# A change to a kernel

A Trainium2 kernel in raw Bass. Each change is traced through the code before it is run; then its result is given, and at the end why.

## The inputs

From the reference program:

~~~python
D_MODEL = 1024
BATCH = 1
SEQ = 256
DEPTH = 2
CHUNK = 64
N_MEM = 256
D_MIX = D_MODEL
D_GLA = D_MIX // 2
D_SGU = D_MIX - D_GLA
GLA_HEADS = 4
D_QK = D_GLA // 2
GLA_DK = D_QK // GLA_HEADS
GLA_DV = D_GLA // GLA_HEADS
GATE_RANK = 16
GATE_TEMP = 16.0
SGU_GROUPS = 4
SGU_BLOCK = 128
SGU_CH = D_SGU // SGU_GROUPS
XATTN_HEADS = 4
XATTN_DH = D_MODEL // XATTN_HEADS
N_EXPERTS = 16
N_EXPERT_GROUPS = 4
EXPERTS_PER_GROUP = N_EXPERTS // N_EXPERT_GROUPS
TOP_K = 2
D_EXPERT = D_MODEL // 2
DN_ALPHA = (2.0 * DEPTH) ** 0.25
DN_BETA = (8.0 * DEPTH) ** -0.25
LN_EPS = 1e-5
RMS_EPS = 1e-6
D_IN = 2 * D_QK + 2 * D_GLA + GATE_RANK + 2 * D_SGU
DEPTH_2 = 1
F32 = jnp.float32
EPS = 1e-6
PLE_DIM = 256
A_HEADS = 8
A_HEAD_DIM = 64
A_WIDTH = A_HEADS * A_HEAD_DIM
MOBA_BLOCK = 256
MOBA_TOPK = 3
MOBA_QCHUNK = 16
SSD_D_INNER = D_MODEL
SSD_HEAD_DIM = 64
SSD_HEADS = SSD_D_INNER // SSD_HEAD_DIM
SSD_GROUPS = 2
SSD_D_STATE = 128
SSD_CONV = 4
SSD_CHUNK = 256
MOE_GROUPS = 4
OFF_Q = 0
def setup_inputs(seed=0):
    out = dict(first_inputs(seed))
    for name, value in second_inputs(seed + 1).items():
        if name != "x":
            out[name + "_2"] = value
    return out
def setup_inputs(seed=0):
    import zlib
    import numpy as np
    out = dict(_drawn_inputs(seed))
    spreads = {}
    factors = {'d_skip_2': 5.133,
     'ssd_norm_g_2': 3.056,
     'ffn_norm_g_2': 2.682,
     'b_rg_2': 4.382,
     'b_re_2': 8.0,
     'final_norm_g_2': 2.857}
    for name, (base, spread) in spreads.items():
        noise = np.random.default_rng([zlib.crc32(name.encode()), seed]).standard_normal(out[name].shape)
        drawn = base * np.exp(spread * noise) if base else spread * noise
        out[name] = jnp.asarray(drawn.astype(out[name].dtype))
    for name, factor in factors.items():
        out[name] = (out[name] * factor).astype(out[name].dtype)
    return out
~~~

## The kernel

This version passes the check below. Parts that the changes do not touch are left out, as marked.

~~~python
from contextlib import ExitStack
import concourse.bass as bass
from concourse import mybir
F32 = mybir.dt.float32
F32R = mybir.dt.float32r
ACT = mybir.ActivationFunctionType
ALU = mybir.AluOpType
AX = mybir.AxisListType.X
P = 128
CHUNK_COLS = 2048
RAW = 4
UNIT = 1024
# ... lines 13 to 24 left out
def build(nc, a, out):
    DEPTH, D = a["w_in"].shape[0], a["w_in"].shape[1]
    T = a["x"].shape[1]
    TT = T // P
    KC = D // P
    NE, FF = a["w_gate"].shape[1], a["w_gate"].shape[3]
# ... lines 31 to 40 left out
    XD = D // XH
# ... lines 42 to 46 left out
    SP = D // SH
# ... lines 48 to 58 left out
    O_Q2, O_K2, O_V2, O_Z2, O_XB2 = 0, 512, 1024, 1536, 1536 + D
    O_DT2 = O_XB2 + CDIM
    O_GA2 = O_DT2 + SH
    O_GB2 = O_GA2 + D
# ... lines 63 to 95 left out
    QUAD = 4
# ... lines 97 to 111 left out
    def plan_moe(gate, up, down):
        nonlocal n_units, plain, next_slot
        moe_at.append((n_units, list(turns)))
# ... lines 115 to 182 left out
    for n in range(N_UNITS // 2):
        since = n - moe_at[expert_loads[n]][0] // 2 if n in expert_loads else 0
        slot = min(range(RAW + (since >= 4) + (since >= 8)), key=lambda k: newest[k])
        raw_slot.append(slot)
        raw_behind.append(newest[slot])
        loads_of[slot] += 1
        raw_turn.append(loads_of[slot])
        newest[slot] = n
    last_lent_unit = 2 * newest[RAW + 1] + 1
    with ExitStack() as ctx:
        def sb(name, shape, dt=F32):
            return ctx.enter_context(nc.sbuf_tensor(name, shape, dt))
        def sem(name):
            return ctx.enter_context(nc.semaphore(name))
# ... lines 197 to 203 left out
        x = sb("x_res", [P, TT, D])
        W1, W2, W3 = (sb(f"work{i}", [P, 2048]) for i in range(1, 4))
        with ExitStack() as dense_only:
            GA, GB = (dense_only.enter_context(nc.sbuf_tensor(f"gate_{k}", [P, 2048], F32)) for k in "ab")
            XB = dense_only.enter_context(nc.sbuf_tensor("xbc", [P, CB * T], F32))
            W0 = dense_only.enter_context(nc.sbuf_tensor("work0", [P, 2048], F32))
        x_first = sb("x_first", [P, KC, QUAD, 2, OWN], F32R)
        out_high, out_low = sb("out_high", [P, D], F32R), sb("out_low", [P, D], F32R)
        turner = sb("turner", [P, 3 * P + 4 * NE], F32R)
        unused = sb("unused", [P, CB * T - 2 * D - 3 * P - 4 * NE])
        picked = [sb(f"picked_{k}", [P, TT, QUAD, 2, OWN], F32R) for k in ("even", "odd")]
        norm_p = sb("norm_params", [P, 2, D])
        ident = sb("ident", [P, P])
        tri = sb("tri", [P, TT, T])
        dist = sb("dist", [P, P + T])
        later = sb("later", [P, P])
        half = sb("half", [P, 2])
        NARROW = DEPTH * RANK + 2 * NE + SH + 4
        nar_high = sb("nar_high", [P, KC, NARROW], F32R)
        nar_low = sb("nar_low", [P, KC, NARROW], F32R)
        colc = sb("colc", [P, (CONV + 1) * CB + DEPTH * SG])
        bias = sb("bias", [P, 16 + 20 + 3 * SH])
        st = sb("stats", [P, 812])
        hT = sb("hT", [P, FC, P], F32R)
        spread = sb("spread", [P, 2, 2 * P + 2 * NE], F32R)
        slot_no = sb("slot_no", [P, OWN])
        exponent = sb("exponent", [P, 8])
        ahead, countdown = sb("ahead", [P, 4, 4]), sb("countdown", [P, 4])
        pairs = sb("pairs", [P, 2, TT * 4, 4, 4])
        csT = W2[0:SH, HB * 384:HB * 384 + T]
        ps = ctx.enter_context(nc.psum_tensor("ps", [P, 2 * SLOTS, 512], F32))
        loaded = [sem(f"loaded{i}") for i in range(RAW + 2)]
        high_ready, low_ready, unit_used = sem("high_ready"), sem("low_ready"), sem("unit_used")
        filled = [sem(f"filled{i}") for i in range(SLOTS)]
        free = [sem(f"free{i}") for i in range(SLOTS)]
        x_loaded = [sem(f"x_loaded{t}") for t in range(TT)]
        names = """ident_ready small_loaded narrow_loaded norm_loaded rank_loaded mixp_loaded mem_loaded rows_loaded p_loaded
            consts_ready narrow_high narrow_ready act_chain dve_chain pool_chain turned_high normed
            soft_ready kdec_ready osq_ready vnorm_ready ymix_ready
            smax_ready exp_ready p_ready router_max router_exp moe_added
            conv_done xbc_ready dt_soft dt_ready e_ready m_ready u_ready usq_ready m2_ready
            arg_ready arg_exp mean_ready centre_ready ssq_ready var_ready rstd_ready stored picks_ready gates_ready routed tok_high tok_low residual_ready""".split()
        S = {n: sem(n) for n in names}
        (picks_made, gates_high, turner_ready, x_filled, x_packed, gu_copied, hidden_filled, silu_done, hidden_done,
         hidden_high, hidden_low, slots_filled, spread_copied, gates_copied, y_high_done, y_low_done, sums_done,
         gate_silu, hid_ready, hid_turned, hid_high, hid_low, y_added) = (
            [sem(f"{n}{m}") for m in range(DEPTH + 1)] for n in
            """picks_made gates_high turner_ready x_filled x_packed gu_copied hidden_filled silu_done hidden_done
            hidden_high hidden_low slots_filled spread_copied gates_copied y_high_done y_low_done sums_done
            gate_silu hid_ready hid_turned hid_high hid_low y_added""".split())
        def slot_ps(name):
            s = job[name][0]
            return ps[:, 2 * s:2 * s + 2, :].rearrange("p b n -> p (b n)")
        def slot_banks(name):
            s = job[name][0]
            return ps[:, 2 * s:2 * s + 2, :]
        def wait_full(eng, name):
            slot, turn = job[name]
            eng.wait_ge(filled[slot], turn + 1)
        def wait_released(eng, name):
            slot, turn = job[name]
            eng.wait_ge(free[slot], turn + 1)
        def frees(ins, name):
            ins.then_inc(free[job[name][0]], 1)
        def wait_unit_used(eng, n):
            if n in last_of_job:
                wait_full(eng, last_of_job[n])
            else:
                eng.wait_ge(unit_used, plain_before[n] + 1)
        def gate_used(m, e):
            return moe_at[m][0] + gate_at(e) + 3
        def up_used(m, e):
            return moe_at[m][0] + gate_at(e) + 7
        def down_used(m, e):
            return moe_at[m][0] + down_at(e) + 3
        def raw_tile(n):
            k = raw_slot[n]
# ... lines 281 to 285 left out
        def wait_lent(eng, n):
            m = expert_loads[n]
            if raw_slot[n] == RAW + 1:
                eng.wait_ge(S["residual_ready"], TT * (m + 1))
                eng.wait_ge(S["tok_low"], TT * (m + 1))
# ... lines 291 to 304 left out
        rows_raw = GA[0:colc.shape[1], 1888:1888 + P]
# ... lines 306 to 316 left out
        state = GA[:, 0:1024].rearrange("p (a c n) -> p a c n", a=PAIRS, c=NCH)
        soft = GA[:, 1024:1536].rearrange("p (t n) -> p t n", t=TT)
        aT = GA[0:RANK + 1, 1600:1600 + T]
# ... lines 320 to 325 left out
        summed = GA[:].rearrange("p (t n) -> p t n", t=TT)
# ... lines 327 to 332 left out
        pT = GA[:].rearrange("p (h b t) -> p h b t", h=XH, b=TT)
        silu_g = W0[:, 0:1024].rearrange("p (t n) -> p t n", t=TT)
        hid = W0[:, 1024:2048].rearrange("p (t n) -> p t n", t=TT)
        y_acc = W1[:].rearrange("p (t n) -> p t n", t=TT)
        gu_own = W2[:, 0:2 * FF]
        siluT, hidT = W2[:, 2 * FF:2 * FF + FC * OWN], W2[:, 2 * FF + FC * OWN:2 * FF + 2 * FC * OWN]
        twice = W2[:, 2 * FF + 2 * FC * OWN:2 * FF + 2 * FC * OWN + OWN]
        x_even = [v[:].rearrange("p c t -> p (c t)").rearrange("p (c e h s) -> p c e h s", c=KC // 2, e=QUAD, h=2) for v in (act_high, act_low)]
        def own_rows(e, c):
            e4 = e % QUAD
            if e // QUAD % 2 == 0:
                return x_first[:, c, e4, :, :].rearrange("p h s -> p (h s)")
            return x_even[c // (KC // 2)][:, c % (KC // 2), e4, :, :].rearrange("p h s -> p (h s)")
        def own_group(q, g):
            if q % 2 == 0:
                return x_first[:, 2 * g:2 * g + 2, :, :, :]
            c = 2 * g % (KC // 2)
            return x_even[2 * g // (KC // 2)][:, c:c + 2, :, :, :]
        x_tok = [v[:].rearrange("p c t -> p (c t)").rearrange("p (t n) -> p t n", t=TT) for v in (aux_high, aux_low)]
        gates = st[:, 512:512 + TT * NE].rearrange("p (t n) -> p t n", t=TT)
        def stat(at, *shape):
            n = 1
            for k in shape:
                n *= k
            flat = st[:, at:at + n]
            if len(shape) == 1:
                return flat
            dims = " ".join("abcd"[:len(shape)])
            return flat.rearrange(f"p ({dims}) -> p {dims}", **dict(zip("abcd", shape)))
        def minus_half(*shape):
            n = 1
            for k in shape:
                n *= k
            if len(shape) == 1:
                return exponent[:, 0:n]
# ... lines 368 to 373 stand in the diff
        o_ms, o_rs = stat(40, TT, GH), stat(48, TT, GH)
        v_bn, v_mv, v_rstd = stat(64, TT, SG, 6), stat(112, TT, SG, 2), stat(128, TT, SG, 1)
        neg_max, p_sum, p_inv = stat(136, TT, XH), stat(144, TT, XH), stat(152, TT, XH)
        e_logits, g_logits = stat(160, TT, NE), stat(192, TT, 4)
        rank, beat, top = stat(200, TT, 4, 4), stat(232, TT, 4, 4), stat(264, TT, 4, 4)
        r_max, r_sum, r_inv = stat(296, TT, 1), stat(298, TT, 1), stat(300, TT, 1)
        g_score, g_max, g_eq = stat(304, TT, 4), stat(312, TT, 1), stat(316, TT, 4)
        g_seen, g_first = stat(324, TT, 4), stat(332, TT, 4)
        probs = stat(340, TT, NE)
        g_prob, e_max, e_pick, m_sel = stat(372, TT, 4), stat(380, TT, 4), stat(388, TT, 4), stat(396, TT, 1)
        dt_in, dt_soft, dt = stat(400, TT, SH), stat(432, TT, SH), stat(464, TT, SH)
        da, cs = stat(544, TT, SH), stat(576, TT, SH)
        neg_max2, p_sum2, p_inv2 = stat(608, TT, 2), stat(612, TT, 2), stat(616, TT, 2)
        u_ms, u_rs = stat(620, TT, SGR), stat(624, TT, SGR)
        pick, at_place = stat(672, TT, NE), stat(704, TT, NE)
        slot_gate, most = stat(806, 2), stat(810, 1)
        crowded = stat(811, 1).bitcast(mybir.dt.int32)
        h_tok = W0[:].rearrange("p (t n) -> p t n", t=TT)
        q2T = W1[:, 0:1024].rearrange("p (f t) -> p f t", f=4)
        k2T = W1[:, 1024:2048].rearrange("p (f t) -> p f t", f=4)
        v2 = W2[:, 0:1024].rearrange("p (t n) -> p t n", t=TT)
        p2 = [W0[:, 1024 * k:1024 * k + 768].rearrange("p (h n) -> p h n", h=2) for k in range(2)]
        p2T = W2[:, 1024:1792].rearrange("p (h n) -> p h n", h=2)
        zs = W3[:].rearrange("p (t n) -> p t n", t=TT)
        PADW = T + CONV - 1
        pad = [(GA, GB)[k][:, 0:4 * PADW].rearrange("p (b t) -> p b t", b=4) for k in range(2)]
        xbcT = XB[:].rearrange("p (b t) -> p b t", b=CB)
        ga = GA[:].rearrange("p (t n) -> p t n", t=TT)
        gb = GB[:].rearrange("p (t n) -> p t n", t=TT)
        xs = W0[:].rearrange("p (t n) -> p t n", t=TT)
        xdt = W1[:].rearrange("p (t n) -> p t n", t=TT)
        decay2 = W2[:, 0:HB * 384].rearrange("p (h n) -> p h n", h=HB)
        cbT = XB[:, 0:768].rearrange("p (g n) -> p g n", g=SGR)
        usq = XB[:, 768:768 + 2048].rearrange("p (t n) -> p t n", t=TT)
        p_tok = norm_p[:, 1, 0:TT * PLE].rearrange("p (t n) -> p t n", t=TT)
        pp = W2[:].rearrange("p (t n) -> p t n", t=TT)
        sig = W3[:].rearrange("p (t n) -> p t n", t=TT)
        def bcast(vec, n):
            return vec.rearrange("(a n) -> a n", a=1).to_broadcast([P, n])
        norms = [(a["ln_g"][l, k], a["ln_b"][l, k]) for l in range(DEPTH) for k in range(3)]
        norms += [(a[k][0] if k != "final_norm_g_2" else a[k], None)
                  for k in ("mix_norm_g_2", "ssd_norm_g_2", "ffn_norm_g_2", "final_norm_g_2")]
        norm_need = []
        for g, b in norms:
            norm_need.append((norm_need[-1] if norm_need else 0) + (16 if b is None else 32))
        block = ctx.enter_context(nc.Block())
        @block.sync
        def _(sp):
            for t in range(TT):
                sp.dma_start(x[:, t, :], a["x"][0, t * P:t * P + P, :]).then_inc(x_loaded[t], 16)
            for n, src in enumerate(stream):
                if raw_behind[n] >= 0:
                    sp.wait_ge(low_ready, 2 * raw_behind[n] + 2)
                if n in expert_loads and raw_slot[n] >= RAW and expert_loads.get(raw_behind[n]) != expert_loads[n]:
                    wait_lent(sp, n)
                dst = raw_tile(n).rearrange("p (c n) -> p c n", c=src.shape[1])
                sp.dma_start(dst, src).then_inc(loaded[raw_slot[n]], 16)
            for t in range(TT):
                sp.wait_ge(S["normed"], TT * (len(norms) - 1) + t + 1)
                sp.dma_start(out[0, t * P:t * P + P, :], sig[:, t, :]).then_inc(S["stored"], 16)
            sp.wait_ge(S["stored"], 16 * TT)
        @block.gpsimd
        def _(pool):
            chain = Counter(pool, S["pool_chain"])
            chain.link(nc.gpsimd.memset(ident[:], 0.0))
            nc.gpsimd.affine_select(ident[:], ident[:], [[-1, P]], ALU.not_equal, 1.0, base=0, channel_multiplier=1).then_inc(S["ident_ready"], 1)
            chain.link(nc.gpsimd.memset(tri[:], 1.0))
            for t in range(TT):
                chain.link(nc.gpsimd.affine_select(tri[:, t, :], tri[:, t, :], [[1, T]], ALU.is_ge, 0.0, base=-P * t, channel_multiplier=-1))
            for t in range(TT):
                at = dist[:, 0:P] if t == 0 else dist[:, P:P + T]
                chain.link(nc.gpsimd.iota(at, [[1, P * (t + 1)]], base=-P * t, channel_multiplier=-1, allow_small_or_imprecise_dtypes=True))
                chain.link(nc.gpsimd.affine_select(at, at, [[-1, P * (t + 1)]], ALU.is_ge, NEG, base=P * t, channel_multiplier=1))
            chain.link(nc.gpsimd.memset(later[:], 1.0))
            chain.link(nc.gpsimd.affine_select(later[:], later[:], [[-1, P]], ALU.is_gt, 0.0, base=0, channel_multiplier=1))
            chain.link(nc.gpsimd.memset(later[LCH:P, 0:LCH], 0.0))
            chain.link(nc.gpsimd.memset(half[:], 0.0))
            chain.link(nc.gpsimd.memset(half[0:LCH, 0:1], 1.0))
            chain.link(nc.gpsimd.memset(half[LCH:P, 1:2], 1.0))
            chain.link(nc.gpsimd.memset(ahead[:], 1.0))
            chain.link(nc.gpsimd.affine_select(ahead[:], ahead[:], [[1, 4], [-1, 4]], ALU.is_gt, 0.0, base=0, channel_multiplier=0))
# ... lines 455 to 468 left out
            def load_small():
# ... lines 470 to 472 left out
                pool.dma_start(rows_raw[nconv + CB:nconv + CB + DEPTH * SG], a["b_s"].rearrange("l g p -> (l g) p")).then_inc(S["rows_loaded"], 16)
                for dst, vec in ((b_router, a["b_router"]), (b_re[:, 0:NE], a["b_re_2"][0]), (b_re[:, NE:NE + 4], a["b_rg_2"][0]),
                               (dt_bias, a["dt_bias_2"][0]), (neg_a, a["a_log_2"][0]), (d_skip, a["d_skip_2"][0])):
                    pool.dma_start(dst, bcast(vec, vec.shape[0])).then_inc(S["small_loaded"], 16)
            def load_mix_params(l):
                pool.dma_start(ws_raw, a["w_s"][l].rearrange("g t s -> t g s")).then_inc(S["mixp_loaded"], 16)
                for dst, vec in ((sln_g, a["sgu_ln_g"]), (sln_b, a["sgu_ln_b"]), (gn_g, a["gla_norm_g"])):
                    pool.dma_start(dst, bcast(vec[l], 512)).then_inc(S["mixp_loaded"], 16)
            roots = 0
            def root(v):
                nonlocal roots
                roots += 1
                pool.wait_ge(S["var_ready"], roots)
                nc.gpsimd.tensor_tensor(v, v, minus_half(*v.shape[1:]), ALU.pow).then_inc(S["rstd_ready"], 1)
            def load_norm(k):
                if k:
                    pool.wait_ge(S["normed"], TT * k)
                g, b = norms[k]
                pool.dma_start(norm_p[:, 0, :], bcast(g, D)).then_inc(S["norm_loaded"], 16)
                if b is not None:
                    pool.dma_start(norm_p[:, 1, :], bcast(b, D)).then_inc(S["norm_loaded"], 16)
            def load_layer(l):
                pool.dma_start(w_a2[0:RANK], a["w_a2"][l]).then_inc(S["rank_loaded"], 16)
                pool.dma_start(w_a2[RANK:RANK + 1], a["b_a"][l].rearrange("(a n) -> a n", a=1)).then_inc(S["rank_loaded"], 16)
                pool.dma_start(mem_tok, a["mem"][0].rearrange("(t p) n -> p t n", p=P)).then_inc(S["mem_loaded"], 16)
                load_mix_params(l)
            load_layer(0)
            load_small()
            load_norm(0)
            for l in range(DEPTH):
                if l:
                    pool.wait_ge(S["normed"], TT * 3 * l)
                    load_layer(l)
# ... lines 506 to 514 stand in the diff
            for t in range(TT):
                root(u_rs[:, t, :])
            load_norm(3 * DEPTH + 2)
            pool.wait_ge(S["m2_ready"], TT)
            pool.dma_start(p_tok, a["p_2"][0, 0].rearrange("(t p) n -> p t n", p=P)).then_inc(S["p_loaded"], 16)
            for t in range(TT):
                root(rstd[:, t, :])
            load_norm(3 * DEPTH + 3)
            for t in range(TT):
                root(rstd[:, t, :])
        @block.tensor
        def _(pe):
            n = 0
            def begin(name):
                slot, turn = job[name]
                if turn:
                    pe.wait_ge(free[slot], turn)
            def full(ins, name):
                ins.then_inc(filled[job[name][0]], 1)
            def three(out, hl_l, hl_r, first, last):
                (lh, ll), (rh, rl) = hl_l, hl_r
                pe.matmul(out, lh, rh, start=first, stop=False)
                pe.matmul(out, lh, rl, start=False, stop=False)
                return pe.matmul(out, ll, rh, start=False, stop=last)
            def unit_ready(n):
                pe.wait_ge(low_ready, n + 1)
            def weights(n, lo, hi):
                return w_high[:, n % SPLIT, lo:hi], w_low[:, n % SPLIT, lo:hi]
            def operand(pair, c, lo, hi):
                return pair[0][:, c, lo:hi], pair[1][:, c, lo:hi]
            MAIN, AUX = (act_high, act_low), (aux_high, aux_low)
            def high_made(*names):
                for name in names:
                    pe.wait_ge(S["turned_high"], turn_no[name])
            def dense_cols(name, src=MAIN, after_two=None, head=None):
# ... lines 550 to 562 left out
                if head is not None:
# ... lines 564 to 577 left out
                for j in range(HEAD if head is not None else 0, 4):
# ... lines 579 to 586 left out
                    if j == 1 and after_two is not None:
                        after_two()
                full(i, name)
            def dense_rows(names, chunks, src=MAIN, head=None, halves=None, tail=False, after_two=None):
# ... lines 591 to 606 left out
                if head is not None or halves is not None:
                    begun = HEAD
                    for t in range(TT):
                        high_made(halves[0] if halves is not None else head[t])
# ... lines 611 to 613 left out
                    for t in range(TT):
                        wait_released(pe, halves[0] if halves is not None else head[t])
# ... lines 616 to 621 left out
                for k in range(begun, ended):
                    unit_ready(n)
                    if halves is not None and k == chunks:
# ... lines 625 to 633 left out
                    if k == 1 and after_two is not None:
# ... lines 635 to 645 left out
            def dense_turned(name, src=MAIN, after_two=None, head=None):
# ... lines 647 to 660 left out
                if head is not None:
# ... lines 662 to 674 left out
                for j in range(HEAD if head is not None else 0, 4):
# ... lines 676 to 685 left out
                    if j == 1 and after_two is not None:
                        after_two()
            def turn_tiles(src, names, ready=None, before=0, idle=(0, 0)):
                for t, name in enumerate(names):
# ... lines 690 to 692 left out
                    if ready is not None:
# ... lines 694 to 706 left out
            def narrow_turned(name, c0, width, head=None):
                begin(name)
                dst = slot_ps(name)[0:width, 0:T]
                if head is not None:
# ... lines 711 to 714 left out
                if head is not None:
# ... lines 716 to 726 left out
            def experts(m):
# ... lines 728 to 730 left out
                pe.wait_ge(S["tok_low"], TT * (m + 1))
# ... lines 732 to 736 left out
                pe.wait_ge(S["routed"], m + 1)
# ... lines 738 to 742 left out
            def gather(m, q, g, dst):
                for c in range(2):
                    for part in range(2):
                        for t in range(TT):
                            c0 = (2 * g + c) * P
                            i = pe.matmul(dst[:, part, c * QUAD * OWN:(c + 1) * QUAD * OWN], x_tok[part][:, t, c0:c0 + P],
# ... lines 749 to 795 left out
            def experts_own(m):
# ... lines 797 to 816 left out
                def slots_turned(e):
                    chosen = [picked[e // QUAD % 2][:, t, e % QUAD, :, :].rearrange("p h s -> p (h s)") for t in range(TT)]
# ... lines 819 to 830 left out
                def add(e):
                    pe.wait_ge(spread_copied[m], e + 1)
                    for y, done in ((out_high, y_high_done), (out_low, y_low_done)):
                        pe.wait_ge(done[m], e + 1)
                        for t in range(TT):
                            for b in range(2):
                                i = pe.matmul(SUMS[t][:, b, :], spread[:, e % 2, (P + 2 * NE) * t:(P + 2 * NE) * t + P], y[:, 512 * b:512 * b + 512],
                                              start=False, stop=(e == NE - 1 and y is out_low))
                            if e == NE - 1 and y is out_low:
                                i.then_inc(sums_done[m], 1)
                pe.wait_ge(x_packed[m], GROUPS - 1)
                for e in range(NE + 2):
# ... lines 843 to 849 left out
                    if e < NE - QUAD:
                        pe.wait_ge(picks_made[m], e // QUAD + 2)
                        pe.wait_ge(x_packed[m], GROUPS + e)
                        gather(m, e // QUAD + 1, e % QUAD, YS)
# ... lines 854 to 857 left out
                    if 0 < e <= NE:
                        pe.wait_ge(hidden_low[m], e)
                        pe.wait_ge(x_packed[m], GROUPS + min(e + 1, NE - QUAD))
# ... lines 861 to 870 left out
            def sums_started(m):
                pe.wait_ge(S["residual_ready"], TT * (m + 1))
# ... lines 873 to 875 left out
            def places(name, m):
                begin(name)
                pe.wait_ge(S["picks_ready"], m + 1)
# ... lines 879 to 889 left out
            for l in range(DEPTH):
# ... lines 891 to 895 left out
                else:
                    turn_tiles(x, (L + "xT0", L + "xT1"), S["normed"], TT * (3 * l - 1), idle=(8, 0))
# ... lines 898 to 971 left out
                dense_cols(L + "xva", AUX, lambda: turn_tiles(x, (L + "x1T0", L + "x1T1"), S["normed"], TT * 3 * l))
# ... lines 973 to 1002 left out
                turn_tiles(x, (L + "x2T0", L + "x2T1"), S["normed"], TT * (3 * l + 1), idle=(2, 7))
# ... lines 1004 to 1007 left out
            turn_tiles(h_tok, ("2.xT0", "2.xT1"), S["normed"], TT * 3 * DEPTH, idle=(26, 0))
# ... lines 1009 to 1042 left out
            def sources():
# ... lines 1044 to 1050 left out
                for g in range(SGR):
                    dst = slot_banks("2.cb")[:, g, :]
                    bT, cT = xbcT[:, D // P + g, :], xbcT[:, D // P + SGR + g, :]
# ... lines 1054 to 1056 left out
                for t in range(TT):
                    begin(f"2.xs{t}")
                    for b in range(D // P):
# ... lines 1060 to 1111 left out
            turn_tiles(zs, ("2.uT0", "2.uT1"), S["normed"], TT * (3 * DEPTH + 1))
# ... lines 1113 to 1115 left out
            turn_tiles(h_tok, ("2.x1T0", "2.x1T1"), S["normed"], TT * (3 * DEPTH + 2), idle=(2, 4))
# ... lines 1117 to 1128 left out
        def _(act):
# ... lines 1130 to 1132 left out
            def split(count):
                nonlocal n
                for _ in range(count):
                    if n < N_UNITS:
                        c = n // 2
                        act.wait_ge(loaded[raw_slot[c]], 16 * raw_turn[c])
                        if n >= SPLIT:
                            wait_unit_used(act, n - SPLIT)
                        A(split_unit(n)[0], raw_unit(n), ACT.Copy).then_inc(high_ready, 1)
                    n += 1
# ... lines 1143 to 1157 left out
            def squared(src, t, **centre):
                A(junk[:, t, :], src, ACT.Square, accum_out=ssq[:, t, :], **centre).then_inc(S["ssq_ready"], 1)
            def second_of_sums(m, src, arrived):
                if arrived is not None:
# ... lines 1162 to 1165 left out
                A(neg_mean[:, 1, :], neg_mean[:, 1, :], ACT.Copy, scale=-1.0 / D).then_inc(S["mean_ready"], 1)
                act.wait_ge(S["mean_ready"], m + 1)
                squared(y_acc[:, 1, :], 1, bias=neg_mean[:, 1, :])
            def experts(m):
# ... lines 1170 to 1173 left out
                act.wait_ge(S["gates_ready"], m + 1)
# ... lines 1175 to 1181 left out
                act.wait_ge(S["routed"], m + 1)
# ... lines 1183 to 1207 left out
            def experts_own(m):
# ... lines 1209 to 1218 left out
                def gate_up(e):
                    wait_unit_used(act, up_used(m, e))
# ... lines 1221 to 1228 left out
                for e in range(NE + 1):
# ... lines 1230 to 1234 left out
                    if 0 < e < NE - QUAD:
                        packed(m, e // QUAD + 1, e % QUAD, YS)
# ... lines 1237 to 1256 left out
            def routing_input(names, src, scale):
                for t in range(TT):
                    tiles_high(act_high, names[t:t + 1], t)
                    A(x_tok[0][:, t, :], src[:, t, :], ACT.Copy).then_inc(S["tok_high"], 1)
                    A(y_acc[:, t, :], x[:, t, :], ACT.Copy, scale=scale).then_inc(S["residual_ready"], 1)
            for l in range(DEPTH):
# ... lines 1263 to 1331 left out
                for t in range(TT):
                    act.wait_ge(S["centre_ready"], TT * l + t + 1)
# ... lines 1334 to 1339 left out
            for t in range(TT):
                act.wait_ge(S["normed"], TT * (3 * DEPTH - 1) + t + 1)
# ... lines 1342 to 1379 left out
            act.wait_ge(S["normed"], TT * (3 * DEPTH + 1))
# ... lines 1381 to 1414 left out
            routing_input(("2.x1T0", "2.x1T1"), h_tok, 1.0)
# ... lines 1416 to 1418 left out
            act.wait_ge(S["arg_ready"], 1)
            A(probs, probs, ACT.Exp).then_inc(S["arg_exp"], 1)
# ... lines 1421 to 1430 left out
        def _(dve):
# ... lines 1432 to 1437 left out
            def split(count):
                nonlocal n
                for _ in range(count):
                    if n < N_UNITS:
                        dve.wait_ge(high_ready, n + 1)
                        V.tensor_tensor(split_unit(n)[1], raw_unit(n), split_unit(n)[0].bitcast(F32), ALU.subtract).then_inc(low_ready, 1)
                    n += 1
# ... lines 1445 to 1460 left out
            def root_inverted(ins):
                nonlocal roots
                roots += 1
                ins.then_inc(S["var_ready"], 1)
            def root_ready():
                dve.wait_ge(S["rstd_ready"], roots)
            def layer_norm(k, src, centred, splits=0):
                for t in range(TT):
# ... lines 1469 to 1472 left out
                    root_inverted(V.tensor_scalar(rstd[:, t, :], mean_var[:, t, 1:2], LN_EPS, None, ALU.add))
                split(splits)
                dve.wait_ge(S["norm_loaded"], norm_need[k])
                for t in range(TT):
                    link(V.scalar_tensor_tensor(centred[:, t, :], src[t], mean_var[:, t, 0:1], norm_p[:, 0, :], ALU.subtract, ALU.mult))
                    dve.wait_ge(S["rstd_ready"], roots - TT + t + 1)
                    V.scalar_tensor_tensor(x[:, t, :], centred[:, t, :], rstd[:, t, :], norm_p[:, 1, :], ALU.mult, ALU.add).then_inc(S["normed"], 1)
            def squares_summed(t):
                nonlocal sums_of_squares
                sums_of_squares += 1
                dve.wait_ge(S["ssq_ready"], sums_of_squares)
                root_inverted(V.tensor_scalar(rstd[:, t, :], ssq[:, t, :], 1.0 / D, LN_EPS, ALU.mult, ALU.add))
            def scaled(t):
                root_ready()
                V.scalar_tensor_tensor(x[:, t, :], x[:, t, :], rstd[:, t, :], norm_p[:, 1, :], ALU.mult, ALU.add).then_inc(S["normed"], 1)
            def norm_of_sums(k, src, arrived):
                dve.wait_ge(S["norm_loaded"], norm_need[k])
                if arrived is not None:
                    dve.wait_ge(arrived, 1)
                for b in range(2):
                    i = V.bn_stats(bn[:, 0, b, :], src[0][:, 512 * b:512 * b + 512])
                link(i)
                link(V.bn_aggr(mean_var[:, 0, :], bn[:, 0, :, :]))
                root_inverted(V.tensor_scalar(rstd[:, 0, :], mean_var[:, 0, 1:2], LN_EPS, None, ALU.add))
                link(V.scalar_tensor_tensor(x[:, 0, :], src[0], mean_var[:, 0, 0:1], norm_p[:, 0, :], ALU.subtract, ALU.mult))
                scaled(0)
                nonlocal means
                means += 1
                dve.wait_ge(S["mean_ready"], means)
                link(V.scalar_tensor_tensor(x[:, 1, :], y_acc[:, 1, :], neg_mean[:, 1, :], norm_p[:, 0, :], ALU.add, ALU.mult))
                squares_summed(1)
                scaled(1)
            def branch_normed(k, names, scale):
                nonlocal centres
                dve.wait_ge(S["norm_loaded"], norm_need[k])
                for t in range(TT):
                    add_branch_tile(names[t], t, summed, scale, neg_mean[:, t, :])
                    V.tensor_scalar(neg_mean[:, t, :], neg_mean[:, t, :], -1.0 / D, None, ALU.mult).then_inc(S["centre_ready"], 1)
                    centres += 1
                    dve.wait_ge(S["centre_ready"], centres)
                    link(V.scalar_tensor_tensor(x[:, t, :], summed[:, t, :], neg_mean[:, t, :], norm_p[:, 0, :], ALU.add, ALU.mult))
                    squares_summed(t)
                    scaled(t)
            def rms_tile(k, t, src, dst, scratch):
                link(V.scalar_tensor_tensor(scratch[:, t, :], src[:, t, :], 1.0 / D, src[:, t, :], ALU.mult, ALU.mult, accum_out=rstd[:, t, :]))
                root_inverted(V.tensor_scalar(rstd[:, t, :], rstd[:, t, :], RMS_EPS, None, ALU.add))
                root_ready()
                dve.wait_ge(S["norm_loaded"], norm_need[k])
                V.scalar_tensor_tensor(dst[:, t, :], src[:, t, :], rstd[:, t, :], norm_p[:, 0, :], ALU.mult, ALU.mult).then_inc(S["normed"], 1)
            def rms_norm(k, src, dst):
                nonlocal sums_of_squares
                dve.wait_ge(S["norm_loaded"], norm_need[k])
                for t in range(TT):
                    sums_of_squares += 1
# ... lines 1527 to 1533 stand in the diff
            def add_branch_tile(name, t, dst, scale, total=None):
                wait_full(dve, name)
                frees(V.scalar_tensor_tensor(dst[:, t, :], x[:, t, :], scale, slot_ps(name), ALU.mult, ALU.add, accum_out=total), name)
                wait_released(dve, name)
            def ranks(v):
                v = v.rearrange("p t g e -> p (t g) e")
                rivals, own = (v.unsqueeze(k).to_broadcast([P, TT * 4, 4, 4]) for k in (2, 3))
                link(V.tensor_tensor(pairs[:, 1], rivals, own, ALU.is_equal))
                V.tensor_tensor(pairs[:, 0], rivals, own, ALU.is_gt)
                link(V.tensor_tensor(pairs[:, 1], pairs[:, 1], ahead[:].unsqueeze(1).to_broadcast([P, TT * 4, 4, 4]), ALU.mult))
                link(V.tensor_tensor(pairs[:, 0], pairs[:, 0], pairs[:, 1], ALU.add))
                link(V.tensor_reduce(rank.rearrange("p t g e -> p (t g) e"), pairs[:, 0], AX, ALU.add))
            def first_best(score):
                link(V.tensor_reduce(g_max, score, AX, ALU.max))
                link(V.tensor_tensor(g_eq, score, g_max.to_broadcast([P, TT, 4]), ALU.is_ge))
                link(V.tensor_tensor(g_seen, g_eq, countdown[:].unsqueeze(1).to_broadcast([P, TT, 4]), ALU.mult))
                link(V.tensor_reduce(m_sel, g_seen, AX, ALU.max))
                link(V.tensor_tensor(g_first, g_seen, m_sel.to_broadcast([P, TT, 4]), ALU.is_ge))
            def normalised(weight):
                link(V.tensor_reduce(r_sum, weight, AX, ALU.add))
                link(V.reciprocal(r_inv, r_sum))
            groups = lambda v: v.rearrange("p t (g e) -> p t g e", g=4)
            over_e = lambda v: v.unsqueeze(3).to_broadcast([P, TT, 4, 4])
            flat = lambda v: v.rearrange("p t g e -> p t (g e)")
            def route_one(l):
                name = f"{l}.router"
                wait_full(dve, name)
                src = slot_ps(name)[:, 0:TT * NE].rearrange("p (t n) -> p t n", t=TT)
                frees(V.tensor_tensor(e_logits, src, b_router.unsqueeze(1).to_broadcast([P, TT, NE]), ALU.add), name)
                wait_released(dve, name)
                link(V.tensor_reduce(r_max, e_logits, AX, ALU.max))
                V.tensor_tensor(probs, e_logits, r_max.to_broadcast([P, TT, NE]), ALU.subtract).then_inc(S["router_max"], 1)
# ... lines 1566 to 1570 left out
                V.scalar_tensor_tensor(groups(pick), rank, 2.0, over_e(g_first), ALU.is_lt, ALU.mult).then_inc(S["picks_ready"], 1)
                link(V.tensor_tensor(top, top, over_e(g_first), ALU.mult))
                normalised(flat(top))
                V.tensor_tensor(gates, flat(top), r_inv.to_broadcast([P, TT, NE]), ALU.mult).then_inc(S["gates_ready"], 1)
            def route_two():
# ... lines 1576 to 1587 left out
                V.scalar_tensor_tensor(groups(pick), rank, 2.0, over_e(g_first), ALU.is_lt, ALU.mult).then_inc(S["picks_ready"], 1)
# ... lines 1589 to 1594 left out
                V.tensor_tensor(probs, probs, pick, ALU.mult).then_inc(S["arg_ready"], 1)
            def gates_two():
                dve.wait_ge(S["arg_exp"], 1)
# ... lines 1598 to 1600 left out
                V.tensor_tensor(gates, probs, r_inv.to_broadcast([P, TT, NE]), ALU.mult).then_inc(S["gates_ready"], 1)
            def place(m):
# ... lines 1603 to 1610 left out
                V.tensor_copy(most, most).then_inc(S["routed"], 1)
            def choose_half(q, h):
                for t in range(TT):
                    i = V.tensor_tensor(picked[q % 2][:, t, :, h, :], slot_no[:].unsqueeze(1).to_broadcast([P, QUAD, OWN]),
                                        at_place[:, t, QUAD * q:QUAD * q + QUAD].unsqueeze(2).to_broadcast([P, QUAD, OWN]), ALU.is_equal)
                return i
            def routing_input_low(names, src, m):
                for t in range(TT):
                    tiles_low(act_low, act_high, names[t:t + 1], t)
                    dve.wait_ge(S["tok_high"], TT * m + t + 1)
                    V.tensor_tensor(x_tok[1][:, t, :], src[:, t, :], x_tok[0][:, t, :].bitcast(F32), ALU.subtract).then_inc(S["tok_low"], 1)
            def experts(m):
                nonlocal n, turned, roots, sums_of_squares, means
                dve.wait_ge(S["routed"], m + 1)
                begun = n, turned, roots, sums_of_squares, means, chain.n
                with dve.If(dve.value_load(crowded[0:1, 0:1], min_val=0, max_val=1) == 0):
                    experts_own(m)
                    if m < DEPTH:
                        finished(m, [ps[:, 2 * s:2 * s + 2, :].rearrange("p b n -> p (b n)") for s in SUM_SLOTS], sums_done[m])
                        split(1)
                ended = n, turned, roots, sums_of_squares, means, chain.n
                assert n == moe_at[m][0] + UNITS * NE + SPLIT
                n, turned, roots, sums_of_squares, means, chain.n = begun
                with dve.Else():
                    experts_all(m)
                    if m < DEPTH:
                        finished(m, [y_acc[:, t, :] for t in range(TT)], None)
                    else:
                        for t in range(TT):
                            V.tensor_copy(x[:, t, :], y_acc[:, t, :]).then_inc(S["moe_added"], 1)
                assert ended == (n, turned, roots, sums_of_squares, means, chain.n)
            def finished(m, sums, arrived):
                norm_of_sums(3 * m + 2, sums, arrived)
                if m < DEPTH - 1:
                    V.memset(aT, 1.0)
                    tiles_low(act_low, act_high, (f"{m + 1}.xT0", f"{m + 1}.xT1"))
                else:
                    dve.wait_ge(S["normed"], TT * 3 * DEPTH)
                    rms_norm(3 * DEPTH, x, h_tok)
                    tiles_low(act_low, act_high, ("2.xT0", "2.xT1"))
            def experts_all(m):
                U, TS, Y0 = (ps[:, 2 * s:2 * s + 2, :] for s in (U_SLOT, T_SLOT, Y0_SLOT))
                split(TAIL)
                dve.wait_ge(S["residual_ready"], TT * (m + 1))
                flat2 = lambda b: b.rearrange("p b n -> p (b n)")
                split(2)
                for e in range(NE):
                    wait_unit_used(dve, up_used(m, e))
                    dve.wait_ge(gate_silu[m], e + 1)
                    for t in range(TT):
                        i = V.scalar_tensor_tensor(hid[:, t, :], silu_g[:, t, :], gates[:, t, e:e + 1], U[:, t, :], ALU.mult, ALU.mult)
                    i.then_inc(hid_ready[m], 1)
                    dve.wait_ge(hid_high[m], e + 1)
                    V.tensor_tensor(aux_low[:, 0:FC, :], flat2(TS).rearrange("p (c t) -> p c t", t=T),
                                    aux_high[:, 0:FC, :].bitcast(F32), ALU.subtract).then_inc(hid_low[m], 1)
                    split(UNITS if e < NE - 1 else 4)
                    wait_unit_used(dve, down_used(m, e))
                    for t, y in enumerate((Y0, TS)):
                        V.tensor_tensor(y_acc[:, t, :], y_acc[:, t, :], flat2(y), ALU.add).then_inc(y_added[m], 1)
                split(SPLIT)
                dve.wait_ge(y_added[m], TT * NE)
            def experts_own(m):
                HS, YS = (ps[:, 2 * s:2 * s + 2, :] for s in (H_SLOT, Y_SLOT))
                flat_banks = lambda b: b.rearrange("p b n -> p (b n)")
                def choose(q):
                    choose_half(q, 0)
                    choose_half(q, 1).then_inc(picks_made[m], 1)
                def product(e):
                    dve.wait_ge(silu_done[m], e + 1)
                    V.tensor_tensor(hidT, siluT, HS[:, 1, FC * OWN:2 * FC * OWN], ALU.mult).then_inc(hidden_done[m], 1)
                def hidden(e):
                    dve.wait_ge(hidden_high[m], e + 1)
                    V.tensor_tensor(hT[:, :, OWN:P], hidT.rearrange("p (c s) -> p c s", c=FC), hT[:, :, 0:OWN].bitcast(F32),
                                    ALU.subtract).then_inc(hidden_low[m], 1)
                def output(e):
# ... lines 1686 to 1700 left out
                for e in range(NE + 1):
                    if e % QUAD == 0 and e < NE - QUAD:
                        if e:
                            dve.wait_ge(slots_filled[m], e)
                        choose(e // QUAD + 1)
# ... lines 1706 to 1953 left out
            dve.wait_ge(S["norm_loaded"], norm_need[3 * DEPTH + 1])
            for t in range(TT):
                dve.wait_ge(S["usq_ready"], t + 1)
                root_inverted(V.tensor_scalar(u_rs[:, t, :], u_ms[:, t, :], float(SGR) / D, RMS_EPS, ALU.mult, ALU.add))
                root_ready()
                for g in range(SGR):
                    at = slice(g * 512, g * 512 + 512)
                    i = V.scalar_tensor_tensor(zs[:, t, at], zs[:, t, at], u_rs[:, t, g:g + 1], norm_p[:, 0, at], ALU.mult, ALU.mult)
                i.then_inc(S["normed"], 1)
# ... lines 1963 to 1979 left out
            for t in range(TT):
                add_branch_tile(f"2.h{t}", t, x, 1.0)
                rms_tile(3 * DEPTH + 2, t, x, h_tok, W2[:].rearrange("p (t n) -> p t n", t=TT))
            routing_input_low(("2.x1T0", "2.x1T1"), h_tok, DEPTH)
# ... lines 1984 to 2013 left out
~~~

## The check

Each version is built for the chip and then run in the instruction-level simulator with its race detector on. The run must end, and the outputs must be finite and agree with the reference within bounds. A version can fail by a data race, a semaphore race, a deadlock, NaN or inf, wrong values, a read of memory that it has not written, or a refusal by the build. The simulator fills memory that was never written with NaN and refuses most reads of bytes that still belong to an earlier tile. The race detector takes semaphore waits and drains, with what follows from them, as order. Queue order serves between TensorE's matmuls and transposes, except in the row-tile case below; on another engine it does not order a compute instruction's write after an earlier compute instruction's read, whatever the distance. It also counts as data races, when nothing orders them, two engines on one PSUM bank and 32-partition quadrant, reads included; two matmuls from different row tiles of one tiling mode into one bank and quadrant; and two Pool instructions in which different Q7 cores both read or both write the same 16 partitions, the cores being counted from each operand's start partition. A wait on an engine's compute instruction covers its earlier compute instructions. Most reads of SBUF or PSUM bytes last written under another tensor's name are refused, padding included.

## Change 1, to the kernel above

~~~diff
--- before.py
+++ after.py
@@ -368,6 +368,7 @@
             dims = " ".join("abc"[:len(shape)])
             return exponent[:, 0:n].rearrange(f"p ({dims}) -> p {dims}", **dict(zip("abc", shape)))
         neg_mean, ssq = stat(632, TT, 1), stat(634, TT, 1)
+        mix_g = GA[:, 0:D]
         junk = GB[:].rearrange("p (t n) -> p t n", t=TT)
         bn, mean_var, rstd = stat(0, TT, 2, 6), stat(24, TT, 2), stat(28, TT, 1)
         chunk_decay = stat(32, PAIRS, NCH)
@@ -506,9 +507,13 @@
                 root(v_rstd)
                 root(o_rs)
                 for k in range(3):
+                    if 3 * l + k + 1 == 3 * DEPTH:
+                        wait_unit_used(pool, up_used(l, NE - QUAD - 1))
+                        pool.dma_start(mix_g, bcast(norms[3 * DEPTH][0], D)).then_inc(S["norm_loaded"], 16)
                     for t in range(TT):
                         root(rstd[:, t, :])
-                    load_norm(3 * l + k + 1)
+                    if 3 * l + k + 1 < 3 * DEPTH:
+                        load_norm(3 * l + k + 1)
             for t in range(TT):
                 root(rstd[:, t, :])
             load_norm(3 * DEPTH + 1)
@@ -1527,7 +1532,7 @@
                     dve.wait_ge(S["ssq_ready"], sums_of_squares)
                     root_inverted(V.tensor_scalar(rstd[:, t, :], ssq[:, t, :], 1.0 / D, RMS_EPS, ALU.mult, ALU.add))
                     root_ready()
-                    V.scalar_tensor_tensor(dst[:, t, :], src[:, t, :], rstd[:, t, :], norm_p[:, 0, :], ALU.mult, ALU.mult).then_inc(S["normed"], 1)
+                    V.scalar_tensor_tensor(dst[:, t, :], src[:, t, :], rstd[:, t, :], mix_g, ALU.mult, ALU.mult).then_inc(S["normed"], 1)
             def add_branch(names, dst, scale):
                 for t, name in enumerate(names):
                     add_branch_tile(name, t, dst, scale)
~~~

### Trace

1. The diff by hunk.
 - Hunk 1 names `mix_g = GA[:, 0:D]`, 1024 of GA's 2048 columns.
 - Hunk 2, on Pool, in the trip with 3l+k+1 = 3·DEPTH: adds a wait on `up_used(l, NE - QUAD - 1)` and a DMA into `mix_g` that adds 16 to `norm_loaded`, both ahead of the two `root` calls; `load_norm(3*DEPTH)` goes, with its wait on `normed`.
 - Hunk 3: `rms_norm` reads `mix_g` instead of `norm_p[:, 0, :]`.

2. Which trip is it? DEPTH = 2, so 3l+k+1 = 6 only at l=1, k=2. First trip, l=0, k=0: `load_norm(1)`, unchanged. Middle, l=1, k=1: `load_norm(5)`, after `normed` >= 10. Last, l=1, k=2: the new wait and DMA, two roots, no load. `load_norm(3 * DEPTH + 1)` is still called after the next two roots and waits for `normed` >= 14. `roots` is unchanged, since the hunk adds no `root`.

3. Is GA free when the DMA writes? GA and GB are released by `dense_only`, and `x_first` is allocated next. With D=1024, KC=8. The size of `unused` makes `out_high`, `out_low`, `turner` and `unused` together CB*T columns, XB's width. The remaining match is `x_first` over GA and GB: 8·4·2·OWN = 4096, which OWN=64 gives. So `mix_g` overlays `x_first[:, 0:2]`.
 `own_rows` reads `x_first` for `e // QUAD % 2 == 0`, that is experts 0–3 and 8–11; experts 12–15 use `x_even`. The last reader is the up product of expert 11, and NE-QUAD-1 = 11. `up_used` names its unit (gate_at+7), and the wait covers PE's earlier reads. The last packing into `x_first` is for q=2, before those products. The data side of this overlay is ordered by that wait.

4. Can Pool's wait hang? `wait_unit_used` waits on PE's progress at expert 11. Pool has no printed work inside the experts, and the roots for k=2 are asked for only in `norm_of_sums`, after `experts_own`. PE therefore does not need Pool first. PE's unit counting in the two branches is left out; DVE's printed assertion gives both branches the same n.

5. Are the bytes read under the right name? The DMA writes GA and `rms_norm` reads GA. Between them `squared` writes `junk`, which is GB. The operand is a fp32 SBUF tensor of [128, 1024], the same shape as `norm_p[:, 0, :]`, so it is legal for VectorE. `rms_norm` is called only with 3*DEPTH in the printed lines.

6. Does the count in `norm_loaded` still mean what the waits take it to mean? The first six norms have both g and b: 32 each. So `norm_need[4]` = 160, `norm_need[5]` = 192, `norm_need[6]` = 160+32+16 = 208. Totals agree.
 Now the order. `load_norm(5)` issues two DMAs at count 160, each adding 16. The consumer is `norm_of_sums(3*m+2, ...)` with m=1: `dve.wait_ge(S["norm_loaded"], norm_need[k])`, value 192, reached in `finished` after `experts_own`.
 In the old code the next increment came from `load_norm(6)`, which first did `pool.wait_ge(S["normed"], TT * k)` with 12; DVE passes 12 only after its wait for 192. Every increment was thereby ordered behind that wait.
 The new DMA is issued once PE has used expert 11's up unit.

7. Does anything place norm 5's landing, or DVE's wait for 192, before the new DMA? Pool never waits on `norm_loaded`. PE's progress through expert 11 depends on routing and expert operands, none of which in the printed lines follows from `norm_loaded` >= 192. The printed DVE wait comes only after the experts. So three DMAs may be in flight on one semaphore: g5 (+16), b5 (+16), mix (+16). The value 192 can be met by g5 and mix while b5 is outstanding, or by a mixture of the engines' partial increments.
 Does the shared Pool queue close this? The Trainium skill's DMA page says completion is not in order per issuing engine, and warns that two DMAs in flight on one semaphore let one fill the other's count. It does not close it.

8. What follows from an early pass? DVE could read `norm_p[:, 1, :]` before b5 has landed. In time the gap is most of an expert phase, so values would probably be right in the run; the missing order remains. The Else branch calls the same `norm_of_sums`, so it has the same flaw.

9. Is the later wait for 208 sound? 208 is the sum of everything issued by then, since `load_norm(7)` waits for `normed` >= 14. That wait is unambiguous.

10. Weighing: the overlay on GA is ordered, and no hang or illegal operand shows. The fault is the new increment of `norm_loaded`, unordered with DVE's wait for 192; it holds on every schedule as missing order. A race on `norm_p` is only its consequence. The forecast is a semaphore race.

Verdict before the run: it fails with a semaphore race (chance of passing: 12 in 100).

### Result

The version failed with a semaphore race.

~~~text
SemaphoreRace: DVE (I-26089) waits for semaphore $122 norm_loaded >= 192, which can be met by Pool (I-959) (incremented it to 176), Pool (I-960) (incremented it to 192) and also by Pool (I-960) (incremented it to 192), Pool (I-962) (incremented it to 208): on hardware the wait may pass after either.
~~~

## Trying a fix

Steps 6 and 7 found it: DVE's wait for 192 should count Pool's I-959 and I-960, norm 5's gain and bias, yet I-960 with I-962, the new `mix_g` DMA, also meets it. In the message's alternative the gain, rather than step 7's bias, is outstanding.

~~~diff
--- before.py
+++ after.py
@@ -510,4 +510,5 @@
                     if 3 * l + k + 1 == 3 * DEPTH:
                         wait_unit_used(pool, up_used(l, NE - QUAD - 1))
+                        pool.wait_ge(S["norm_loaded"], norm_need[3 * DEPTH - 1])
                         pool.dma_start(mix_g, bcast(norms[3 * DEPTH][0], D)).then_inc(S["norm_loaded"], 16)
                     for t in range(TT):
~~~

Pool now holds the `mix_g` DMA until `norm_loaded` reaches 192, so its increment follows both that DVE's wait counts. Only 192 can have been issued by then, so Pool's own wait is unambiguous, and both DMAs were issued earlier, so it cannot hang. The totals 192 and 208 stand. The remaining risk is a hidden data race on GA: a left-out reader of `x_first` after expert 11, or a left-out writer of GA before `rms_norm` ends. Chance of passing: 86 in 100.

The patched version passed the check.

The run confirms that Pool's wait for `norm_need[3 * DEPTH - 1]`, 192, closes the race with no further fault in the simulator; the patched version was not run on a chip. The patch gives up only the overlap of the mix load with norm 5's two loads; the early load into GA stays.

## Why change 1 failed

The rule comes from the message: a wait fails if different increments can meet it. An increment that the wait does not count is safe when it is ordered after the wait, or after the increments that the wait counted.

Before the change, `pool.wait_ge(S["normed"], TT * k)` in `load_norm(6)` gave the first order. `wait_unit_used` gives neither; the patched wait gives the second.

A chip is exposed too. The Trainium skill's DMA page says completion is not FIFO per issuing engine and reports stale reads on trn2 from two in-flight DMAs sharing a semaphore. The expert phase makes a late g5 or b5 unlikely here, but nothing in the failing version orders it; not run on a chip.

The trace in hindsight. Steps 6 and 7 decided it and hold: they found the lost guard on `normed` and the increment that can stand in for one of norm 5's. Step 7 named g5 and mix as the pair, the message b5 and mix; from 160 both make 192.

Step 3 rested partly on left-out lines: the packing and PE's own-expert products are not printed in full, and OWN=64 was inferred by matching widths. Step 4 also relied on unprinted unit counting. Step 8's remark that values would probably be right is a guess, not run.

The patched version keeps `mix_g` in GA and the same `up_used` wait, so its pass settles the overlay and hang doubts of steps 3 to 5 for the checker only.

To carry over. When a DMA that increments a shared count is moved earlier, find which wait kept its increment behind the consumer's earlier threshold. If that wait goes, check whether the new increment can fill in for a DMA still in flight.
